# A change to a kernel

A Trainium2 kernel in Tile. Each change is traced through the code before it is run; then its result is given, and at the end why.

## The inputs

From the reference program:

~~~python
D_MODEL = 1024
BATCH = 1
SEQ = 512
DEPTH = 2
GRID_W = 64
CTX_LEN = 256
N_MIXERS = 2
BLK = 128
WINDOW = 128
ROPE_BASE = 10000.0
EPS = 1e-6
NEG_INF = -1e30
A_HEADS = 16
A_KV_HEADS = 4
A_GROUP = A_HEADS // A_KV_HEADS
A_HEAD_DIM = 64
A_WIDTH = A_HEADS * A_HEAD_DIM
A_KV_WIDTH = A_KV_HEADS * A_HEAD_DIM
A_IN = A_WIDTH + 2 * A_KV_WIDTH + A_WIDTH
B_HEADS = 16
B_NOPE = 64
B_ROPE = 32
B_V = 64
B_Q_RANK = 256
B_KV_RANK = 128
B_WIDTH = B_HEADS * B_V
B_IN = B_Q_RANK + B_KV_RANK + B_ROPE + B_WIDTH
CHUNK = 64
HEAD_DIM = 64
ROPE_THETA = 10000.0
A_Q_HEADS = (D_MODEL // 2) // HEAD_DIM
A_KV_HEADS_2 = A_Q_HEADS // 4
A_WINDOW = 128
A_PREV_CHUNKS = A_WINDOW // CHUNK
B_KEY_DIM = 128
B_VAL_DIM = 128
B_HEADS_2 = (D_MODEL // 2) // B_VAL_DIM
B_BLOCK = 32
C_HEADS = D_MODEL // HEAD_DIM
C_PREV_CHUNKS = 8
REL_CLIP = 128
D_FF = 2816
CONV_WIDTH = 3
A_Q_DIM = A_Q_HEADS * HEAD_DIM
A_KV_DIM = A_KV_HEADS_2 * HEAD_DIM
B_QK_DIM = B_HEADS_2 * B_KEY_DIM
ODD_IN = 3 * C_DIM
def setup_inputs(seed=0):
    out = dict(first_inputs(seed))
    for name, value in second_inputs(seed + 1).items():
        if name != "x":
            out[name + "_2"] = value
    return out
def setup_inputs(seed=0):
    import zlib
    import numpy as np
    out = dict(_drawn_inputs(seed))
    spreads = {}
    factors = {'norm_g_0': 4.621,
     'a_sinks_0': 8.0,
     'norm_g_1': 7.003,
     'b_q_norm_1': 8.0,
     'b_kv_norm_1': 4.59,
     'even_sinks_2': 8.0,
     'hgrn_norm_w_2': 3.477,
     'ffn_conv_b_2': 3.54}
    for name, (base, spread) in spreads.items():
        noise = np.random.default_rng([zlib.crc32(name.encode()), seed]).standard_normal(out[name].shape)
        drawn = base * np.exp(spread * noise) if base else spread * noise
        out[name] = __import__('jax').numpy.asarray(drawn.astype(out[name].dtype))
    for name, factor in factors.items():
        out[name] = (out[name] * factor).astype(out[name].dtype)
    return out
~~~

## The kernel

This version passes the check below. Parts that the changes do not touch are left out, as marked.

~~~python
from contextlib import ExitStack
import numpy as np
import concourse.bass as bass
import concourse.tile as tile
from concourse import mybir
F32 = mybir.dt.float32
F32R = mybir.dt.float32r
BF16 = mybir.dt.bfloat16
I32 = mybir.dt.int32
AF = mybir.ActivationFunctionType
ALU = mybir.AluOpType
AX = mybir.AxisListType
PSUM = bass.MemoryType.PSUM
P = 128
D = 1024
S = 512
C = 256
EPS = 1e-6
NF = 22
BIG = 1e30
COLS = {}
def _col_layout():
    if COLS:
        return
    o = 0
    for n, w in (("ng0", 8), ("ng1", 8), ("bq", 2), ("bkv", 1), ("n00", 8), ("n02", 8), ("n10", 8),
                 ("n12", 8), ("cw0", 66), ("cw1", 66), ("cb0", 22), ("cb1", 22), ("lb0", 4), ("lb1", 4),
                 ("gn", 4)):
        COLS[n] = (o, w)
        o += w
    COLS["_n"] = o
_col_layout()
def _tiles(w, groups):
    kc = w.shape[0] // P
    w3 = w.reshape(kc, P, w.shape[1])
    return np.stack([np.ascontiguousarray(w3[:, :, g].transpose(1, 0, 2)).reshape(P, -1) for g in groups])
def _nat(w, ksub, cols):
    kc, n = w.shape[0] // P, w.shape[1]
    w3 = w.reshape(kc, P, n)
    out = []
    for c in range(0, n, cols):
        for k in range(0, kc, ksub):
            out.append(np.ascontiguousarray(w3[k:k + ksub, :, c:c + cols].transpose(1, 0, 2)).reshape(P, -1))
    return np.stack(out)
def _cols(v):
    return np.ascontiguousarray(v.reshape(-1, P).T)
def _axial(rot):
    row = np.repeat(np.arange(S // 64), 64).astype(np.float32)
    col = np.tile(np.arange(64), S // 64).astype(np.float32)
    nf = rot // 4
    inv = (np.float32(10000.0) ** (-np.arange(nf, dtype=np.float32) / np.float32(nf))).astype(np.float32)
    ar, ac = row[:, None] * inv, col[:, None] * inv
    ang = np.concatenate([ar, ar, ac, ac], -1).astype(np.float32)
    return np.cos(ang).astype(np.float32), np.sin(ang).astype(np.float32)
# ... lines 55 to 67 left out
def _consts():
# ... lines 69 to 76 left out
    c["rope_a"] = np.concatenate([np.tile(ca.T, (2, 1)), np.tile(sa.T, (2, 1))], 1)
    c["rot_a"] = _rotmat(64, True, 2)
    cb, sb = _axial(32)
    c["rope_b"] = np.concatenate([np.tile(cb.T, (4, 1)), np.tile(sb.T, (4, 1))], 1)
# ... lines 81 to 87 left out
    c["rope_e"] = np.concatenate([np.tile(ce.T, (4, 1)), np.tile(se.T, (4, 1))], 1)
    c["rot_e"] = _rotmat(64, False, 2)
    q, k = np.arange(P)[:, None], np.arange(P)[None, :]
    z = np.zeros((P, P), np.float32)
    pv = np.where(k >= q, 0.0, BIG).astype(np.float32)
    nx = np.where(k <= q, 0.0, BIG).astype(np.float32)
    c["mask_a"] = np.concatenate([z, z, pv, z, nx, z, z, z, nx], 1).astype(ml_dtypes.bfloat16)
    k2 = np.arange(2 * P)[None, :]
    bad = ((q < 64) & (k2 >= 192)) | ((q >= 64) & (k2 < 64))
# ... lines 97 to 99 left out
def _layout(x):
# ... lines 101 to 150 left out
    a["o_o"] = _nat(f("odd_w_out_2")[0], 2, 512)
    tab = f("odd_rel_bias_2")[0]
    a["o_bias"] = np.concatenate([tab[:, 1:], np.repeat(tab[:, -1:], 640 - 256, 1)], 1)
    for l in (0, 1):
        w = f("ffn_w_up_2")[l]
# ... lines 156 to 176 left out
def blk(x, b):
    if isinstance(x, tuple):
        x, b = x[b // 2], b % 2
    return x[:, b * P:(b + 1) * P]
def run(g):
    for _ in g:
        pass
def chain(*gs):
    for g in gs:
        yield from g
def mix(*gs):
    gs = [g for g in gs if g is not None]
    live = list(gs)
# ... lines 190 to 199 left out
def merge(*gs):
    run(mix(*gs))
class Prog:
    def __init__(self, tc, I, out, dbg=None, stop=None):
        self.tc, self.nc, self.I, self.out = tc, tc.nc, I, out
        self._dbg, self.stop = dbg, stop
        self.n = 0
    def nm(self, s):
        self.n += 1
        return f"{s}_{self.n}"
    def dbg(self, name, ap):
        if self._dbg is not None and name in self._dbg:
            self.nc.sync.dma_start(self._dbg[name], ap)
    def t(self, pool, shape, dt, tag, bufs=None):
        return pool.tile(shape, dt, name=self.nm(tag), tag=tag, bufs=bufs)
    def act(self, out, in_, func=AF.Identity, **kw):
        self.nc.scalar.activation(out, in_, func, **kw)
    def mm(self, out, l, r, start, stop, **kw):
        self.nc.tensor.matmul(out, l, r, start=start, stop=stop, **kw)
    def wchunk(self, src, n=1024, ext=None):
        nc = self.nc
        hp, hb = (self.wp, self.wb[1]) if ext is None else (ext, 1)
        raw = self.t(self.wp, [P, 1024], F32, "raw", self.wb[0])
        nc.sync.dma_start(raw[:, :n], src)
        H = self.t(hp, [P, 1024], F32R, "wH", hb)
        L = self.t(hp, [P, 1024], F32R, "wL", hb)
        self.act(H[:, :n], raw[:, :n])
        nc.vector.tensor_sub(L[:, :n], raw[:, :n], H[:, :n].bitcast(F32))
        return H, L
    def bcast(self, ap, pool, n, tag, bufs=1):
        tl = self.t(pool, [P, n], F32, tag, bufs)
        self.nc.sync.dma_start(tl, ap.partition_broadcast(P))
        return tl
    def gemm_T(self, W, toks, off=0, kc=8):
        H, L = W
        for k in range(kc):
            st = slice(off + k * P, off + (k + 1) * P)
            for j, (w, hl) in enumerate(((H, 0), (H, 1), (L, 0))):
                for X, n, ps in toks:
                    self.mm(ps, w[:, st], X[hl][k][:, :n], start=(k == 0 and j == 0), stop=(k == kc - 1 and j == 2))
                yield
    def rstd(self, ms, n=1):
        r = self.t(self.sm, [P, n], F32, f"rstd{n}", 6)
        self.nc.gpsimd.tensor_tensor(r, ms, self.c_mh[:, :n] if n <= 4 else self.c_mh512[:, :n], op=ALU.pow)
        return r
    def ms_row(self, x, scale=1.0 / 32.0):
        j = self.t(self.np_, [P, D], F32, "xhat", self.nb)
        ss = self.t(self.sm, [P, 1], F32, "ss", 6)
        self.act(j, x, AF.Square, scale=scale, accum_out=ss)
        self.nc.vector.tensor_scalar(ss, ss, EPS, None, op0=ALU.add)
        return self.rstd(ss), j
    def norm_T(self, x, X, b, ps, acol, bcol=None):
# ... lines 252 to 254 left out
        for g in range(2):
# ... lines 256 to 259 left out
            for kk in range(4):
                k = 4 * g + kk
                H, L = X[0][k][:, b * P:(b + 1) * P], X[1][k][:, b * P:(b + 1) * P]
                if bcol is None:
                    self.act(H, tp[:, kk, :], scale=acol[:, k:k + 1])
                    nc.vector.scalar_tensor_tensor(L, tp[:, kk, :], acol[:, k:k + 1], H.bitcast(F32),
                                                   op0=ALU.mult, op1=ALU.subtract)
# ... lines 267 to 272 left out
    def out_proj(self, W, nch, X, nblk, ps, consume, wl=None, order=None):
        for g in range(2):
            tail = min(4, nch)
            pst = [None] * nblk
            def emit(b, i, HL):
                if pst[b] is None:
                    pst[b] = self.t(ps, [P, 512], F32, "mm", 6)
                for kk in range(2):
                    k = 2 * i + kk
                    ws = slice(kk * 512, kk * 512 + 512)
                    for j, (hl, w) in enumerate(((0, 0), (0, 1), (1, 0))):
                        self.mm(pst[b], blk(X[hl][k], b), HL[w][:, ws], start=(k == 0 and j == 0),
                                stop=(k == 2 * nch - 1 and j == 2))
            for i in range(nch - tail):
                HL = self.wchunk(W[g * nch + i])
# ... lines 288 to 294 left out
    def ada_prep(self):
        nc = self.nc
        cc = self.t(self.cp, [16, P], F32, "cc", 1)
        nc.sync.dma_start(cc, self.I["cc"])
        th = self.t(self.cp, [16, P], F32, "cth", 1)
        self.act(th, cc, AF.Tanh, scale=0.5)
        nc.vector.tensor_scalar(cc, cc, 0.5, None, op0=ALU.mult)
        nc.vector.scalar_tensor_tensor(th, th, 1.0, cc, op0=ALU.add, op1=ALU.mult)
        return th
    def ada_stat(self, th, ps):
        nc = self.nc
        tp = self.t(ps, [P, 512], F32, "tp")
        nc.tensor.transpose(tp[:, :16], th, self.ident[:16, :16])
        st = self.t(self.cp, [P, 8, P], F32R, "adast", 1)
        nc.vector.memset(st.bitcast(F32), 0.0)
        v = tp[:, :16].rearrange("p (j k) -> p j k", j=2)
        for j in range(2):
            H, L = st[:, :, 64 * j], st[:, :, 64 * j + 32]
            self.act(H, v[:, j])
            nc.vector.tensor_sub(L, v[:, j], H.bitcast(F32))
        self.adast = st
    def ada_chunk(self, l, c, ps, pool, yb=3):
        pm = self.t(ps, [P, 512], F32, "mm", 6)
        for i in range(4):
            HL = self.wchunk(self.I[f"ada{l}"][c * 4 + i])
            for kk in range(2):
                k = 2 * i + kk
                for w in range(2):
                    self.mm(pm, self.adast[:, k, :], HL[w][:, kk * 512:kk * 512 + 512],
                            start=(k == 0 and w == 0), stop=(k == 7 and w == 1))
        A = self.t(pool, [P, 512], F32, "y", yb)
        self.act(A, pm)
        br = self.t(pool, [1, 512], F32, "y", yb)
        self.nc.sync.dma_start(br, self.I[f"adab{l}"][c:c + 1, :])
        return A, br
    def ada_cols(self, l, ps, pool):
        nc = self.nc
        tp = self.t(ps, [P, 512], F32, "tp")
        sel2 = self.sel.rearrange("p (j m) -> p j m", j=2)[:, :, 0]
        for c in range(4):
            A, br = self.ada_chunk(l, c, ps, pool)
            for f in range(4):
                m = 4 * c + f
                self.mm(tp[:, 2 * m:2 * m + 2], A[:, f * P:(f + 1) * P], sel2, start=True, stop=False)
                self.mm(tp[:, 2 * m:2 * m + 2], br[:, f * P:(f + 1) * P], self.ones[0:1, 0:2], start=False, stop=True)
        o, w = COLS[f"ng{l}"]
        g = self.cols[:, o:o + w]
        v = tp[:, :32].rearrange("p (s k j) -> p s k j", s=2, j=2)
        a = self.t(self.cp, [P, 2, 8], F32, f"ada_a{l}", 1)
        b = self.t(self.cp, [P, 2, 8], F32, f"ada_b{l}", 1)
        for j in range(2):
            nc.vector.scalar_tensor_tensor(a[:, j], v[:, 1, :, j], 1.0, g, op0=ALU.add, op1=ALU.mult)
            nc.vector.tensor_copy(b[:, j], v[:, 0, :, j])
        return a, b
    def ada_gates(self, l, ps, pool, gates):
        for c in range(2):
            A, br = self.ada_chunk(l, 4 + c, ps, pool)
            for j, gt in enumerate(gates):
                pm = self.t(ps, [P, 512], F32, "mm", 6)
                self.mm(pm, self.sel[:, j * P:(j + 1) * P], A, start=True, stop=False)
                self.mm(pm, self.ones[0:1, :], br, start=False, stop=True)
                self.act(gt[c], pm)
    def rope(self, ps_q, psp, pool, tab, rot):
        nc = self.nc
        qs = self.t(pool, [P, S], F32, "tmp", 3)
        self.act(qs, ps_q)
        pr = self.t(psp, [P, 512], F32, "tp")
        self.mm(pr, rot, qs, start=True, stop=True)
        t2 = self.t(pool, [P, S], F32, "tmp", 3)
        nc.vector.tensor_mul(t2, pr, tab[:, S:])
        nc.vector.tensor_mul(qs, qs, tab[:, :S])
        nc.vector.tensor_add(qs, qs, t2)
        return qs
    def split(self, H, L, src, scale=None):
        if scale is None:
            self.act(H, src)
            self.nc.vector.tensor_sub(L, src, H.bitcast(F32))
        else:
            self.act(H, src, scale=scale)
            self.nc.vector.scalar_tensor_tensor(L, src, scale, H.bitcast(F32), op0=ALU.mult, op1=ALU.subtract)
    def dcopy(self, out, in_):
        self.nc.sync.dma_start(out.bitcast(F32), in_.bitcast(F32))
    def o_sum(self, ps, n, dst, pool):
        t = self.t(pool, [P, 512], F32, "tmp", 3)
        self.act(t[0:64, :n], ps[64:128, :n])
        self.nc.vector.tensor_add(dst, ps[0:64, :n], t[0:64, :n])
    def silu_gate(self, ps_g, n, dst, pool):
        nc = self.nc
        th = self.t(pool, [P, 512], F32, "tmp", 3)
        self.act(th[:, :n], ps_g, AF.Tanh, scale=0.5)
        nc.vector.scalar_tensor_tensor(th[:, :n], th[:, :n], 1.0, ps_g, op0=ALU.add, op1=ALU.mult)
        nc.vector.scalar_tensor_tensor(dst, dst, 0.5, th[:, :n], op0=ALU.mult, op1=ALU.mult)
    def res_gate(self, xs, gate, pool, after):
        nc = self.nc
        def consume(g, b, ps):
            sl = slice(g * 512, g * 512 + 512)
            t = self.t(pool, [P, 512], F32, "y", 3)
            nc.vector.tensor_mul(t, ps, gate(b)[g])
            nc.vector.tensor_add(xs[b][:, sl], xs[b][:, sl], t)
            if g == 1:
                after(b)
        return consume
    def res_norm(self, xs, nw, pool, after):
        nc = self.nc
        hold = {}
        def consume(g, b, ps):
            sl = slice(g * 512, g * 512 + 512)
            if g == 0:
                hold[b] = [self.t(self.sm, [P, 2], F32, "ss2", 5)]
            ss = hold[b][0]
            y = self.t(pool, [P, 512], F32, "y", 6)
            self.act(y, ps, AF.Square, scale=1.0 / 32.0, accum_out=ss[:, g:g + 1])
            nc.vector.tensor_mul(y, ps, nw[:, sl])
            hold[b].append(y)
# ... lines 409 to 417 left out
    def colv(self, n):
        o, w = COLS[n]
        return self.cols[:, o:o + w]
    def split_o(self, OT, pool, OC=None):
        n = S if OC is None else C + S
        H, L = [], []
        for k in range(8):
            h = self.t(pool, [P, n], F32R, f"oH{k}", 1)
            l = self.t(pool, [P, n], F32R, f"oL{k}", 1)
            if OC is not None:
                self.split(h[:, :C], l[:, :C], OC[k])
            self.split(h[:, n - S:], l[:, n - S:], OT[k])
            H.append(h)
            L.append(l)
        return H, L
    def newX(self):
        return ([self.t(self.gp, [P, S], F32R, f"XH{k}", 1) for k in range(8)],
                [self.t(self.gp, [P, S], F32R, f"XL{k}", 1) for k in range(8)])
    def newO(self):
        return [self.t(self.op, [P, S], F32, f"OT{k}", 1) for k in range(8)]
    def oslot(self, k, dt=F32R):
        return self.t(self.op, [P, C], dt, f"OC{k}", 1)
    def pool(self, es, name, side="left"):
        return es.enter_context(self.tc.tile_pool(name=name, bufs=1, reuse_waits="tile", side=side))
    def psum(self, es, name):
        return es.enter_context(self.tc.tile_pool(name=name, bufs=2, space=PSUM, reuse_waits="tile"))
    def block1(self):
        nc, tc, I = self.nc, self.tc, self.I
        with ExitStack() as eb, ExitStack() as es:
# ... lines 447 to 466 left out
            OT, OC = self.newO(), [self.oslot(k, F32) for k in range(8)]
# ... lines 468 to 476 left out
            with ExitStack() as e2:
                tmp, ps = self.pool(e2, "A2"), self.psum(e2, "A2p")
                self.np_ = tmp
                OX = self.split_o(OT, tmp, OC)
# ... lines 481 to 489 left out
                def after(b):
                    if b < 2:
                        self.norm_T(xs[b], Xc, b, ps, a[:, 1], b_[:, 1])
                    else:
                        self.norm_T(xs[b], X, b - 2, ps, a[:, 0], b_[:, 0])
# ... lines 495 to 499 left out
            OT = self.newO()
# ... lines 501 to 505 left out
        with ExitStack() as e2:
            tmp, ps = self.pool(e2, "B2"), self.psum(e2, "B2p")
            self.np_ = tmp
            OX = self.split_o(OT, tmp)
# ... lines 510 to 514 left out
            def after(b):
                r, _ = self.ms_row(self.x[b])
                nc.vector.scalar_tensor_tensor(self.x[b], self.x[b], r, fg, op0=ALU.mult, op1=ALU.mult)
                self.norm_T(self.x[b], X, b, ps, self.colv("n00"))
# ... lines 519 to 522 left out
    def attn_a(self, X, Xc, OT, OC, pool, ps):
        nc, I = self.nc, self.I
        rope = self.t(pool, [P, 2 * S], F32, "rope", 1)
        nc.scalar.dma_start(rope, I["rope_a"])
        rot = self.t(pool, [P, P], F32, "rot", 1)
        nc.scalar.dma_start(rot, I["rot_a"])
        mask = self.t(pool, [P, 9 * P], BF16, "mask", 1)
        nc.scalar.dma_start(mask, I["mask_a"])
# ... lines 531 to 533 left out
        V = [self.t(pool, [P, 4, P], F32R, f"V{b}", 1) for b in range(6)]
        K, Q = {}, {}
        def toks():
            px = self.t(ps, [P, 512], F32, "pj", 2)
            pc = self.t(ps, [P, 512], F32, "pj", 2)
            return px, pc, [(X, S, px), (Xc, C, pc[:, :C])]
        def g_v():
            HL = [self.wchunk(I["a_v"][i]) for i in range(2)]
            for b in range(6):
                src, bb = (Xc, b) if b < 2 else (X, b - 2)
                pm = self.t(ps, [P, 512], F32, "pj", 2)
                for k in range(8):
                    for j, (hl, w) in enumerate(((0, 0), (0, 1), (1, 0))):
                        self.mm(pm[:, :256], src[hl][k][:, bb * P:(bb + 1) * P],
                                HL[k // 4][w][:, (k % 4) * 256:(k % 4) * 256 + 256],
                                start=(k == 0 and j == 0), stop=(k == 7 and j == 2))
                    yield
                pv = pm[:, :256].rearrange("p (h d) -> p h d", h=4)
                self.split(V[b][:, :, 0:64], V[b][:, :, 64:128], pv)
        def g_k(pr):
            W = self.wchunk(I["a_k"][pr])
            px, pc, tk = toks()
            yield from self.gemm_T(W, tk)
            kf = self.rope(px, ps, pool, rope, rot)
            kH = self.t(pool, [P, 768], F32R, "tH", 1)
            kL = self.t(pool, [P, 768], F32R, "tL", 1)
            self.split(kH[:, :C], kL[:, :C], pc[:, :C])
            self.split(kH[:, C:], kL[:, C:], kf)
            for e in range(2):
                k2 = self.t(pool, [P, 2, 768], F32R, "K", 2)
                for i, src in enumerate((kH, kL)):
                    for hf in range(2):
                        self.dcopy(k2[64 * hf:64 * hf + 64, i, :], src[64 * e:64 * e + 64, :])
                K[2 * pr + e] = k2
            yield
        def g_q(t):
            W = self.wchunk(I["a_q"][t])
            px, pc, tk = toks()
            yield from self.gemm_T(W, tk)
            qf = self.rope(px, ps, pool, rope, rot)
            qH = self.t(pool, [P, 768], F32R, "tH", 1)
            qL = self.t(pool, [P, 768], F32R, "tL", 1)
            self.split(qH[:, :C], qL[:, :C], pc[:, :C], -0.125)
            self.split(qH[:, C:], qL[:, C:], qf, -0.125)
            for e in range(2):
# ... lines 579 to 583 left out
        def g_g(t):
            W = self.wchunk(I["a_g"][t])
            px, pc, tk = toks()
            yield from self.gemm_T(W, tk)
            self.silu_gate(pc[:, :C], C, OC[t], pool)
            self.silu_gate(px, S, OT[t], pool)
            yield
        def head(n):
            t, e = n // 2, n % 2
            kv = 2 * (t // 4) + e
            h = kv * 4 + t % 4
            return self.head_a(Q[n], K[kv], V, kv, h, OT[t], OC[t], 64 * e, sink, nsink, mask, pool, ps)
# ... lines 596 to 609 left out
        merge(s2, g_g(7))
    def small_soft(self, nm, l, sinkcol, n):
        nc = self.nc
        if sinkcol is not None:
            es = self.t(self.sm, [P, 4], F32, "es", 3)
            self.act(es[:, :n], nm[:, :n], AF.Exp, bias=sinkcol)
            nc.vector.tensor_add(l[:, :n], l[:, :n], es[:, :n])
        r = self.t(self.sm, [P, 4], F32, "rl", 3)
        nc.vector.reciprocal(r[:, :n], l[:, :n])
        return r
    def scale(self, i, x, r):
        if i % 2:
            self.nc.vector.tensor_scalar(x, x, r, None, op0=ALU.mult)
        else:
            self.act(x, x, scale=r)
    def pt_pair(self, pool, tag, bufs):
        return (self.t(pool, [P, 512], F32R, tag + "H", bufs), self.t(pool, [P, 512], F32R, tag + "L", bufs))
    def head_a(self, Q, K, V, kv, h, OT, OC, p0, sink, nsink, mask, pool, ps):
        nc = self.nc
        sc, ns = sink[:, h:h + 1], nsink[:, h:h + 1]
        st = {}
        def scores(n):
            st["nmc"] = nmc = self.t(self.sm, [P, 4], F32, "nm", 6)
            st["lc"] = lc = self.t(self.sm, [P, 4], F32, "l", 6)
            Sp = self.t(ps, [P, 512], F32, "S", 3)
# ... lines 635 to 638 left out
            nc.vector.tensor_scalar(nmc[:, :2], nmc[:, :2], ns, None, op0=ALU.min)
            st["Pc"] = Pt = self.t(pool, [P, 640], F32, "P", 8)
            for i in range(2):
                self.act(Pt[:, i * C:(i + 1) * C], Sp[:, i * C:(i + 1) * C], AF.Exp, scale=-1.0,
                         bias=nmc[:, i:i + 1], accum_out=lc[:, i:i + 1])
            yield
            st["nm"] = nm = self.t(self.sm, [P, 4], F32, "nm", 6)
            st["l"] = l = self.t(self.sm, [P, 4], F32, "l", 6)
            st["P"] = []
            for i in range(4):
                q = Q[:, C + i * P:C + (i + 1) * P]
                lo, hi = max(0, i - 1), min(3, i + 1)
                nl = (hi - lo + 1) * P
                Pt = self.t(pool, [P, 640], F32, "P", 8)
                kw = lambda w: K[:, w, C + lo * P:C + lo * P + nl]
                if i == 0 or i == 3:
# ... lines 655 to 663 left out
                    mo = 5 if i == 0 else 0
                    nc.vector.tensor_tensor_reduce(out=Pt[:, :512], in0=Sp, in1=mask[:, mo * P:(mo + 4) * P],
                                                   scale=1.0, scalar=ns, op0=ALU.add, op1=ALU.min,
                                                   accum_out=nm[:, i:i + 1])
                    n_ = 512
                else:
# ... lines 670 to 672 left out
                    nmt = self.t(self.sm, [P, 1], F32, "nmt", 4)
                    nc.vector.tensor_tensor_reduce(out=Pt[:, :C], in0=Sc[:, :C], in1=mask[:, 0:C],
                                                   scale=1.0, scalar=ns, op0=ALU.add, op1=ALU.min, accum_out=nmt)
                    Sl = self.t(ps, [P, 512], F32, "S", 3)
                    for w in range(2):
                        self.mm(Sl[:, :nl], q, kw(w), start=w == 0, stop=w == 1)
                    nc.vector.tensor_tensor_reduce(out=Pt[:, C:C + nl], in0=Sl[:, :nl], in1=mask[:, 2 * P:5 * P],
                                                   scale=1.0, scalar=nmt, op0=ALU.add, op1=ALU.min,
                                                   accum_out=nm[:, i:i + 1])
                    n_ = C + nl
                self.act(Pt[:, :n_], Pt[:, :n_], AF.Exp, scale=-1.0, bias=nm[:, i:i + 1], accum_out=l[:, i:i + 1])
                st["P"].append((Pt, n_))
                yield
        def values():
            Pt = st["Pc"]
            r = self.small_soft(st["nmc"], st["lc"], sc, 2)
            for i in range(2):
                self.scale(i, Pt[:, i * C:(i + 1) * C], r[:, i:i + 1])
            tp = self.t(ps, [P, 512], F32, "tp")
            for j in range(2):
                for i in range(2):
                    nc.tensor.transpose(tp[:, (2 * j + i) * P:(2 * j + i + 1) * P],
                                        Pt[:, (2 * i + j) * P:(2 * i + j + 1) * P], self.ident)
            PT = self.pt_pair(pool, "PT", 4)
            self.split(PT[0], PT[1], tp)
            yield
            po = self.t(ps, [P, 512], F32, "po", 1)
            for n in range(4):
                self.mm(po[:, :C], V[n // 2][:, kv, :], PT[n % 2][:, n // 2 * C:(n // 2 + 1) * C],
                        start=n == 0, stop=n == 3)
            self.o_sum(po, C, OC[p0:p0 + 64], pool)
            yield
            Ps = st["P"]
            r = self.small_soft(st["nm"], st["l"], sc, 4)
            for i, (Pt, n_) in enumerate(Ps):
                self.scale(i, Pt[:, :n_], r[:, i:i + 1])
            po = self.t(ps, [P, 512], F32, "po", 1)
            for kb in range(6):
                if kb < 2:
                    qs, at = range(4), lambda i: kb
                else:
                    b = kb - 2
                    qs, at = range(max(0, b - 1), min(3, b + 1) + 1), lambda i: 2 + b - max(0, i - 1)
                tp = self.t(ps, [P, 512], F32, "tp")
                i0, nn = qs[0], len(qs) * P
                for i in qs:
                    nc.tensor.transpose(tp[:, (i - i0) * P:(i - i0 + 1) * P],
                                        Ps[i][0][:, at(i) * P:(at(i) + 1) * P], self.ident)
                PT = self.pt_pair(pool, "PT", 4)
                self.split(PT[0][:, :nn], PT[1][:, :nn], tp[:, :nn])
                for w in range(2):
                    self.mm(po[:, i0 * P:i0 * P + nn], V[kb][:, kv, :], PT[w][:, :nn],
                            start=(kb == 0 and w == 0), stop=(kb == 5 and w == 1))
                yield
            self.o_sum(po, S, OT[p0:p0 + 64], pool)
        return scores(0), values()
    def attn_b(self, X, Xc, OT, bp, es_xc):
        nc, I = self.nc, self.I
# ... lines 731 to 736 left out
        with ExitStack() as es:
            tmp, ps = self.pool(es, "B0"), self.psum(es, "B0p")
            tab = self.t(tmp, [P, 4, 2, 32], F32, "tabkr", 1)
            nc.scalar.dma_start(tab.rearrange("p b s d -> p (b s d)"), I["rope_kr"])
            HLs = [self.wchunk(I["b_c"][i], 832, tmp if i == 3 else None) for i in range(4)]
            for b in range(6):
                src, bb, o = (Xc, b, 256) if b < 2 else (X, b - 2, 0)
                pm = self.t(ps, [P, 512], F32, "mm", 6)
                for k in range(8):
                    for j, (hl, w) in enumerate(((0, 0), (0, 1), (1, 0))):
                        self.mm(pm[:, o:416], src[hl][k][:, bb * P:(bb + 1) * P],
                                HLs[k // 2][w][:, (k % 2) * 416 + o:(k % 2) * 416 + 416],
# ... lines 749 to 753 left out
                if b >= 2:
                    self.act(xh[:, 0:256], pm[:, 0:256], AF.Square, scale=1.0 / 16.0, accum_out=ms[:, 0:1])
                    nc.vector.tensor_scalar(ms[:, 0:1], ms[:, 0:1], EPS, None, op0=ALU.add)
                    r = self.rstd(ms, 2)
                    nc.vector.tensor_scalar(xh[:, 0:256], pm[:, 0:256], r[:, 0:1], None, op0=ALU.mult)
                    r = r[:, 1:2]
                    rot = self.t(self.sm, [P, 32], F32, "krr", 2)
                    v4 = lambda a: a.rearrange("p (a b c) -> p a b c", a=2, b=2)
                    pk, sn = v4(pm[:, 384:416]), v4(tab[:, bb, 1])
                    for z in range(2):
                        nc.vector.tensor_mul(v4(rot)[:, :, z], pk[:, :, 1 - z], sn[:, :, z])
                    nc.vector.tensor_mul(xh[:, 384:416], pm[:, 384:416], tab[:, bb, 0])
                    nc.vector.tensor_add(xh[:, 384:416], xh[:, 384:416], rot)
                else:
                    r = self.rstd(ms[:, 1:2])
                    nc.vector.tensor_copy(xh[:, 384:416], pm[:, 384:416])
                nc.vector.tensor_scalar(xh[:, 256:384], pm[:, 256:384], r, None, op0=ALU.mult)
                tp = self.t(ps, [P, 4, P], F32, "tp")
                for k in range(0 if b >= 2 else 2, 3):
                    nc.tensor.transpose(tp[:, k, :], xh[:, k * P:(k + 1) * P], self.ident)
                nc.tensor.transpose(tp[0:32, 3, :], xh[:, 384:416], self.ident)
                if b >= 2:
                    for k in range(2):
                        self.split(cqH[k][:, bb * P:(bb + 1) * P], cqL[k][:, bb * P:(bb + 1) * P], tp[:, k, :], bq[:, k:k + 1])
                sl = slice(bb * P, (bb + 1) * P)
                if b < 2:
                    self.split(kcH[:, sl], kcL[:, sl], tp[:, 2, :], bkv)
                else:
                    self.split(kvH[:, sl], kvL[:, sl], tp[:, 2, :], bkv)
                sl = slice(b % 2 * P, (b % 2 + 1) * P)
                self.split(kr[0][b // 2][0:32, sl], kr[1][b // 2][0:32, sl], tp[0:32, 3, :])
            for t in range(8):
                W = self.wchunk(I["b_g"][t])
                pg = self.t(ps, [P, 512], F32, "mm", 6)
                run(self.gemm_T(W, [(X, S, pg)]))
                self.act(OT[t], pg, AF.Tanh, scale=0.5)
                nc.vector.scalar_tensor_tensor(OT[t], OT[t], 1.0, pg, op0=ALU.add, op1=ALU.mult)
        es_xc.close()
        with ExitStack() as es:
            pool, ps = self.pool(es, "B3"), self.psum(es, "B3p")
            rope = self.t(pool, [P, 2 * S], F32, "rope", 1)
            nc.scalar.dma_start(rope, I["rope_b"])
            rot = self.t(pool, [P, P], F32, "rot", 1)
            nc.scalar.dma_start(rot, I["rot_b"])
            sc = -float(96.0 ** -0.5)
            Q, K, V = {}, {}, {}
            WK = self.wchunk(I["b_uk"])
            cq = (cqH, cqL)
            kvx = ([kvH], [kvL])
            kvc = ([kcH], [kcL])
            def g_qk(t):
                g, e = t // 2, t % 2
                if e == 0:
                    V["q"] = self.wchunk(I["b_uq"][g], 768)
                    pj = self.t(ps, [P, 512], F32, "pj", 1)
                    yield from self.gemm_T(V["q"], [(cq, S, pj)], 0, 2)
                    qr = self.rope(pj, ps, pool, rope, rot)
                    V["r"] = self.xslot(4)
                    self.split(*V["r"], qr, sc)
                    yield
                hs = [2 * t, 2 * t + 1]
                pj = self.t(ps, [P, 512], F32, "pj", 1)
                yield from self.gemm_T(V["q"], [(cq, S, pj)], 256 * (1 + e), 2)
                tq = self.xslot(5)
                self.split(*tq, pj, sc)
                yield
                for j, h in enumerate(hs):
                    Q[h] = [self.t(pool, [P, S], F32R, f"Q{i}", 3) for i in range(2)]
                    for i in range(2):
                        self.dcopy(Q[h][i][0:64, :], tq[i][64 * j:64 * j + 64, :])
                        self.dcopy(Q[h][i][64:96, :], V["r"][i][32 * (h % 4):32 * (h % 4) + 32, :])
                px = self.t(ps, [P, 512], F32, "pj", 1)
                yield from self.gemm_T(WK, [(kvx, S, px)], 128 * t, 1)
                xk, ck = self.xslot(6), self.xslot(7)
                self.split(xk[0], xk[1], px)
                pc = self.t(ps, [P, 512], F32, "pj", 1)
                yield from self.gemm_T(WK, [(kvc, C, pc[:, :C])], 128 * t, 1)
                self.split(ck[0][:, :C], ck[1][:, :C], pc[:, :C])
                for j, h in enumerate(hs):
                    K[h] = [self.t(pool, [P, C + S], F32R, f"K{i}", 3) for i in range(2)]
                    for i in range(2):
                        self.dcopy(K[h][i][0:64, :C], ck[i][64 * j:64 * j + 64, :C])
                        self.dcopy(K[h][i][0:64, C:], xk[i][64 * j:64 * j + 64, :])
                        for z in range(3):
                            self.dcopy(K[h][i][64:96, z * C:(z + 1) * C], kr[i][z][0:32, :])
                yield
            def g_v(g):
                if g == 0:
                    V["w"] = self.wchunk(I["b_uv"])
                H, L = V["w"]
                V[g] = []
                for b in range(6):
                    pv = self.t(ps, [P, 512], F32, "pj", 1)
                    lH, lL, bb = (kcH, kcL, b) if b < 2 else (kvH, kvL, b - 2)
                    for n, (l, w) in enumerate(((lH, H), (lH, L), (lL, H))):
                        self.mm(pv[:, :256], l[:, bb * P:(bb + 1) * P], w[:, g * 256:(g + 1) * 256], start=n == 0, stop=n == 2)
                    vb = self.t(pool, [P, 4, P], F32R, "V", 8)
                    p3 = pv[:, :256].rearrange("p (h d) -> p h d", h=4)
                    self.split(vb[:, :, 0:64], vb[:, :, 64:128], p3)
                    V[g].append(vb)
                    yield
            run(g_v(0))
            run(g_qk(0))
            s2 = None
            for h in range(16):
                s1, nxt = self.head_b(Q[h], K[h], V, h, OT[h // 2], pool, ps)
                fill = [g_qk(h // 2 + 1)] if h % 2 == 0 and h < 14 else []
                if h % 4 == 2 and h < 14:
                    fill.append(g_v(h // 4 + 1))
                merge(s1, s2, chain(*fill))
                s2 = nxt
            merge(s2)
    def head_b(self, Q, K, V, h, OT, pool, ps):
        nc = self.nc
        st = {"P": []}
        p0 = 64 * (h % 2)
        def scores():
            st["nm"] = nm = self.t(self.sm, [P, 4], F32, "nm", 6)
            st["l"] = l = self.t(self.sm, [P, 4], F32, "l", 6)
            for i in range(4):
                Sp = self.t(ps, [P, 2, 512], F32, "S2", 2)
                qs = slice(i * P, (i + 1) * P)
                for f in range(2):
                    ks = slice(f * 384, f * 384 + 384)
                    for n, (a, b) in enumerate(((0, 0), (0, 1), (1, 0))):
                        self.mm(Sp[:, f, :384], Q[a][0:96, qs], K[b][0:96, ks], start=n == 0, stop=n == 2)
                nc.vector.tensor_reduce(nm[:, i:i + 1], Sp[:, :, :384], axis=AX.XY, op=ALU.min)
                Pt = self.t(pool, [P, 768], F32, "P", 7)
                self.act(Pt.rearrange("p (f k) -> p f k", f=2), Sp[:, :, :384], AF.Exp, scale=-1.0,
                         bias=nm[:, i:i + 1], accum_out=l[:, i:i + 1])
                st["P"].append(Pt)
                yield
        def values():
            Ps = st["P"]
            r = self.small_soft(st["nm"], st["l"], None, 4)
            for i, Pt in enumerate(Ps):
                self.scale(i, Pt, r[:, i:i + 1])
            po = self.t(ps, [P, 512], F32, "po", 1)
            for kb in range(6):
                tp = self.t(ps, [P, 512], F32, "tp")
                for i in range(4):
                    nc.tensor.transpose(tp[:, i * P:(i + 1) * P], Ps[i][:, kb * P:(kb + 1) * P], self.ident)
                PT = self.pt_x()
                self.split(PT[0], PT[1], tp)
                for w in range(2):
                    self.mm(po, V[h // 4][kb][:, h % 4, :], PT[w], start=(kb == 0 and w == 0), stop=(kb == 5 and w == 1))
                yield
            t = self.t(pool, [P, 512], F32, "tmp", 3)
            self.act(t[0:64], po[64:128])
            o = self.t(pool, [P, 512], F32, "tmp", 3)
            nc.vector.tensor_add(o[p0:p0 + 64], po[0:64], t[0:64])
            nc.vector.scalar_tensor_tensor(OT[p0:p0 + 64], o[p0:p0 + 64], 0.5, OT[p0:p0 + 64], op0=ALU.mult, op1=ALU.mult)
        return scores(), values()
    def mixer_end(self, OT, W, nw, pre, tag, dbgname):
        with ExitStack() as es:
            tmp, ps = self.pool(es, tag), self.psum(es, tag + "p")
            self.np_ = tmp
            OX = self.split_o(OT, tmp)
            nwt = self.bcast(nw, tmp, D, "nw")
            self.X = X = self.newX()
            acol = self.colv(pre)
            self.out_proj(W, 4, OX, 4, ps,
                          self.res_norm(self.x, nwt, tmp, lambda b: self.norm_T(self.x[b], X, b, ps, acol)))
    def ffn(self, l, pre):
        nc, I = self.nc, self.I
        X = self.X
        cw, cb = self.colv(f"cw{l}"), self.colv(f"cb{l}")
        with ExitStack() as es:
            tmp, ps = self.pool(es, f"F{l}"), self.psum(es, f"F{l}p")
            self.np_ = tmp
            HH, HL = [], []
            oc = [self.t(self.op, [P, S], F32R, f"OT{k}", 1) for k in range(8)]
            for m in range(NF):
                pu, pv = self.t(ps, [P, 512], F32, "mm", 6), self.t(ps, [P, 512], F32, "mm", 6)
                run(self.gemm_T(self.wchunk(I[f"up{l}"][2 * m]), [(X, S, pu)]))
                run(self.gemm_T(self.wchunk(I[f"up{l}"][2 * m + 1]), [(X, S, pv)]))
                w = lambda j: cw[:, j * NF + m:j * NF + m + 1]
                c = self.t(tmp, [P, S], F32, "y", 6)
                self.act(c, pu, scale=w(2), bias=cb[:, m:m + 1])
                nc.vector.scalar_tensor_tensor(c[:, 1:], pu[:, :S - 1], w(1), c[:, 1:], op0=ALU.mult, op1=ALU.add)
                nc.vector.scalar_tensor_tensor(c[:, 2:], pu[:, :S - 2], w(0), c[:, 2:], op0=ALU.mult, op1=ALU.add)
                self.act(c, c, AF.Gelu)
                nc.vector.tensor_mul(c, c, pv)
                if m < 4:
                    h, lo = oc[2 * m], oc[2 * m + 1]
# ... lines 939 to 952 left out
                def after(b):
                    nc.sync.dma_start(self.out[b * P:(b + 1) * P], self.x[b])
# ... lines 955 to 957 left out
                def after(b):
                    self.norm_T(self.x[b], Xn, b, ps, acol)
            self.out_proj(I[f"dn{l}"], 11, (HH, HL), 4, ps, self.res_norm(self.x, nwt, tmp, after))
    def even(self):
        nc, I = self.nc, self.I
        X = self.X
        OT = self.newO()
        with ExitStack() as es:
            pool, ps = self.pool(es, "E"), self.psum(es, "Ep")
            ld = lambda n, shape, dt=F32: self.load(pool, n, shape, dt)
            rope, rot = ld("rope_e", [P, 2 * S]), ld("rot_e", [P, P])
            mask, mh = ld("mask_e", [P, 2 * P]), ld("mask_h", [P, P], I32)
            sink = self.bcast(I["e_sink"], pool, 8, "sink")
# ... lines 971 to 973 left out
            nc.vector.tensor_sub(lb[:, 0], self.colv("lb0"), self.colv("lb1"))
            self.act(lb[:, 0], lb[:, 0], AF.Tanh, scale=0.5)
            nc.vector.tensor_scalar(lb[:, 0], lb[:, 0], 0.5, 0.5, op0=ALU.mult, op1=ALU.add)
            nc.vector.tensor_scalar(lb[:, 2], lb[:, 0], -0.5, 0.5, op0=ALU.mult, op1=ALU.add)
# ... lines 978 to 983 left out
            K, Q, V, F, I_ = [], {}, [], {}, []
            def proj(W):
                pj = self.t(ps, [P, 512], F32, "pj", 2)
                yield from self.gemm_T(self.wchunk(W), [(X, S, pj)])
                return pj
            def g_k():
                pj = yield from proj(I["e_ka"][0])
                kf = self.rope(pj, ps, pool, rope, rot)
                tH, tL = self.t(pool, [P, S], F32R, "tH", 1), self.t(pool, [P, S], F32R, "tL", 1)
                self.split(tH, tL, kf)
                for e in range(2):
                    k2 = self.t(pool, [P, 2, S], F32R, f"K{e}", 1)
                    for i, src in enumerate((tH, tL)):
                        for hf in range(2):
                            self.dcopy(k2[64 * hf:64 * hf + 64, i, :], src[64 * e:64 * e + 64, :])
                    K.append(k2)
                yield
            def g_v():
                pj = yield from proj(I["e_va"][0])
                vt = self.t(pool, [P, S], F32, "tmp", 3)
                self.act(vt, pj)
                tp = self.t(ps, [P, 512], F32, "tp")
                for b in range(4):
# ... lines 1007 to 1013 left out
            def g_q(t):
                pj = yield from proj(I["e_qa"][t])
                qf = self.rope(pj, ps, pool, rope, rot)
                tH, tL = self.t(pool, [P, S], F32R, "tH", 1), self.t(pool, [P, S], F32R, "tL", 1)
                self.split(tH, tL, qf, -0.125)
                for e in range(2):
                    q2 = self.t(pool, [P, S], F32R, "Q", 3)
                    self.dcopy(q2[0:64, :], tH[64 * e:64 * e + 64, :])
                    self.dcopy(q2[64:128, :], tL[64 * e:64 * e + 64, :])
                    Q[2 * t + e] = q2
                yield
            def g_attn():
                yield from g_k()
                yield from g_v()
                yield from g_q(0)
                s2 = None
                for h in range(8):
                    t = h // 2
                    s1, nxt = self.head_e(Q[h], K[t // 2], V, t // 2, h, OT[t], 64 * (h % 2), sink, nsink, mask, pool, ps)
                    yield from mix(s1, s2, g_q(t + 1) if h % 2 == 0 and t < 3 else None)
                    s2 = nxt
                yield from s2
            def g_f(h):
                pj = yield from proj(I["e_fb"][h])
                f = F[h] = self.t(pool, [P, S], F32, f"f{h}", 1)
                self.act(f, pj, AF.Tanh, scale=0.5)
                nc.vector.tensor_scalar(f, f, lb[:, 2, h:h + 1], lb[:, 1, h:h + 1], op0=ALU.mult, op1=ALU.add)
                yield
            def g_i():
                HLs = [self.wchunk(I["e_ib"][i], ext=pool if i == 3 else None) for i in range(4)]
                for b in range(4):
                    pm = self.t(ps, [P, 512], F32, "pj", 2)
                    for k in range(8):
                        for j, (hl, w) in enumerate(((0, 0), (0, 1), (1, 0))):
                            self.mm(pm, X[hl][k][:, b * P:(b + 1) * P], HLs[k // 2][w][:, (k % 2) * 512:(k % 2) * 512 + 512],
                                    start=(k == 0 and j == 0), stop=(k == 7 and j == 2))
# ... lines 1050 to 1054 left out
            def g_h(h):
# ... lines 1056 to 1071 left out
                self.act(v16(e1), cm[:, :, 16:48], AF.Exp)
                self.act(v16(kd), cm[:, :, 16:48], AF.Exp, scale=-1.0)
                nc.vector.tensor_sub(v16(ke), cm[:, :, 47:48].to_broadcast([P, 16, 32]), cm[:, :, 16:48])
                self.act(ke, ke, AF.Exp)
# ... lines 1076 to 1087 left out
                U = self.t(pool, [P, 4, 4, P], F32, "U", 1)
# ... lines 1089 to 1131 left out
            def g_g(h):
                pg = yield from proj(I["e_gb"][h])
                self.silu_gate(pg, S, OT[4 + h], pool)
                yield
# ... lines 1136 to 1146 left out
    def head_e(self, Q, K, V, kv, h, OT, p0, sink, nsink, mask, pool, ps):
        nc = self.nc
        sc, ns = sink[:, h:h + 1], nsink[:, h:h + 1]
        st = {"P": []}
        def scores():
            st["nm"] = nm = self.t(self.sm, [P, 4], F32, "nm", 6)
            st["l"] = l = self.t(self.sm, [P, 4], F32, "l", 6)
            for i in range(4):
# ... lines 1155 to 1157 left out
                for w in range(2):
                    self.mm(Sp[:, :n], Q[:, i * P:(i + 1) * P], K[:, w, lo * P:lo * P + n], start=w == 0, stop=w == 1)
                Pt = self.oslot((4 * h + i) % 8, F32)
                nc.vector.tensor_tensor_reduce(out=Pt[:, :n], in0=Sp[:, :n], in1=mask[:, 2 * P - n:], scale=1.0, scalar=ns,
                                               op0=ALU.add, op1=ALU.min, accum_out=nm[:, i:i + 1])
                self.act(Pt[:, :n], Pt[:, :n], AF.Exp, scale=-1.0, bias=nm[:, i:i + 1], accum_out=l[:, i:i + 1])
                st["P"].append((Pt, n))
                yield
        def values():
            Ps = st["P"]
            r = self.small_soft(st["nm"], st["l"], sc, 4)
            for i, (Pt, n) in enumerate(Ps):
                nc.vector.tensor_scalar(Pt[:, :n], Pt[:, :n], r[:, i:i + 1], None, op0=ALU.mult)
            po = self.t(ps, [P, 512], F32, "po", 1)
            for g in range(2):
                tp = self.t(ps, [P, 512], F32, "tp")
                z = 0
                at = []
                for kb in (2 * g, 2 * g + 1):
                    qs = [i for i in (kb, kb + 1) if i < 4]
                    at.append((kb, z, len(qs) * P))
                    for i in qs:
                        pos = kb - max(0, i - 1)
                        nc.tensor.transpose(tp[:, z:z + P], Ps[i][0][:, pos * P:(pos + 1) * P], self.ident)
                        z += P
                PT = self.pt_pair(pool, "PT", 2)
                self.split(PT[0][:, :z], PT[1][:, :z], tp[:, :z])
                for kb, o, n in at:
                    for w in range(2):
                        self.mm(po[:, kb * P:kb * P + n], V[kb][:, kv, :], PT[w][:, o:o + n],
                                start=(kb == 0 and w == 0), stop=(kb == 3 and w == 1), skip_group_check=True)
                yield
            self.o_sum(po, S, OT[p0:p0 + 64], pool)
        return scores(), values()
    def odd(self):
        nc, I = self.nc, self.I
        X = self.X
        OT = self.newO()
        with ExitStack() as es:
            pool, ps = self.pool(es, "O"), self.psum(es, "Op")
            Q, K, V = {}, {}, {}
            def proj(W):
                pj = self.t(ps, [P, 512], F32, "pj", 2)
                yield from self.gemm_T(self.wchunk(W), [(X, S, pj)])
                return pj
            def g_qk(t):
                for nme, dst, dup in (("o_q", Q, False), ("o_k", K, True)):
                    pj = yield from proj(I[nme][t])
                    tH, tL = self.t(pool, [P, S], F32R, "tH", 1), self.t(pool, [P, S], F32R, "tL", 1)
                    self.split(tH, tL, pj, None if dup else 0.125)
                    for e in range(2):
                        if dup:
                            k2 = self.t(pool, [P, 2, S], F32R, "K", 3)
                            for i, src in enumerate((tH, tL)):
                                for hf in range(2):
                                    self.dcopy(k2[64 * hf:64 * hf + 64, i, :], src[64 * e:64 * e + 64, :])
# ... lines 1214 to 1220 left out
            def g_v(g):
                HL = [self.wchunk(I["o_v"][2 * g + i]) for i in range(2)]
# ... lines 1223 to 1235 left out
            def head(h):
                R = self.t(pool, [P, S], F32, "R", 2)
                b = I["o_bias"]
                src = bass.AP(tensor=b.tensor, offset=b.offset + h * 640, ap=[[1, P], [1, S]])
                nc.sync.dma_start(R, src)
                nc.gpsimd.memset(R[0:64, 0:64], -BIG)
                return self.head_o(Q[h], K[h], V, h, OT[h // 2], 64 * (h % 2), R, pool, ps)
# ... lines 1243 to 1258 left out
    def head_o(self, Q, K, V, h, OT, p0, R, pool, ps):
        nc = self.nc
        st = {"P": []}
# ... lines 1262 to 1278 left out
        def values():
            Ps = st["P"]
            r = self.small_soft(None, st["l"], None, 4)
            for i, (Pt, n) in enumerate(Ps):
                nc.vector.tensor_scalar(Pt[:, :n], Pt[:, :n], r[:, i:i + 1], None, op0=ALU.mult)
            po = self.t(ps, [P, 512], F32, "po", 1)
            for kb in range(4):
                tp = self.t(ps, [P, 512], F32, "tp")
                n = (4 - kb) * P
                for i in range(kb, 4):
                    nc.tensor.transpose(tp[:, (i - kb) * P:(i - kb + 1) * P], Ps[i][0][:, kb * P:(kb + 1) * P], self.ident)
                PT = self.pt_pair(pool, "PT", 3)
                self.split(PT[0][:, :n], PT[1][:, :n], tp[:, :n])
                for w in range(2):
                    self.mm(po[:, kb * P:], V[h // 4][kb][:, h % 4, :], PT[w][:, :n],
                            start=(kb == 0 and w == 0), stop=(kb == 3 and w == 1))
                yield
            self.o_sum(po, S, OT[p0:p0 + 64], pool)
        return scores(), values()
    def load(self, pool, name, shape, dt):
        tl = self.t(pool, shape, dt, name, 1)
        self.nc.scalar.dma_start(tl, self.I[name])
        return tl
    def xslot(self, k):
        return self.t(self.gp, [P, S], F32R, f"XH{k}", 1), self.t(self.gp, [P, S], F32R, f"XL{k}", 1)
    def pt_x(self):
        k = self.ptn = (getattr(self, "ptn", -1) + 1) % 4
        return self.xslot(k)
    def build(self):
        nc, tc, I = self.nc, self.tc, self.I
        with ExitStack() as glob:
# ... lines 1310 to 1312 left out
            self.wp = glob.enter_context(tc.tile_pool(name="w", bufs=1))
            self.cp = glob.enter_context(tc.tile_pool(name="const", bufs=1))
            self.gp = glob.enter_context(tc.tile_pool(name="X", bufs=1))
            self.sm = glob.enter_context(tc.tile_pool(name="small", bufs=1))
# ... lines 1317 to 1343 left out
_SHAPE = (S, D)
def kernel(**inputs):
    import concourse.bacc as bacc
    from concourse.bass_utils import run_bass_kernel_spmd
    arrays = _layout(inputs)
    nc = bacc.Bacc("TRN2", target_bir_lowering=False, num_devices=1)
    I = {k: nc.dram_tensor("in_" + k, v.shape, mybir.dt.from_np(v.dtype), kind="ExternalInput").ap()
         for k, v in arrays.items()}
    out = nc.dram_tensor("out", _SHAPE, F32, kind="ExternalOutput").ap()
    with tile.TileContext(nc) as tc:
        Prog(tc, I, out).build()
    r = run_bass_kernel_spmd(nc, [{"in_" + k: v for k, v in arrays.items()}], core_ids=[0])
    return r.results[0]["out"].reshape(1, S, D)
~~~

## The check

Each version is built for the chip and then run in the instruction-level simulator with its race detector on. The run must end, and the outputs must be finite and agree with the reference within bounds. A version can fail by a data race, a semaphore race, a deadlock, NaN or inf, wrong values, a read of memory that it has not written, or a refusal by the build. The simulator fills memory that was never written with NaN and refuses most reads of bytes that still belong to an earlier tile. Tile gives a tile its slot at its first write; tiles of one tag take their slots in the order in which the code first writes them, while other ready work may be reordered; a deadlock over slots is found when the kernel is built. The race detector takes semaphore waits and drains, with what follows from them, as order. Queue order serves between TensorE's matmuls and transposes, except in the row-tile case below; on another engine it does not order a compute instruction's write after an earlier compute instruction's read, whatever the distance. It also counts as data races, when nothing orders them, two engines on one PSUM bank and 32-partition quadrant, reads included; two matmuls from different row tiles of one tiling mode into one bank and quadrant; and two Pool instructions in which different Q7 cores both read or both write the same 16 partitions, the cores being counted from each operand's start partition. A wait on an engine's compute instruction covers its earlier compute instructions. Most reads of SBUF or PSUM bytes last written under another tensor's name are refused, padding included.

## Change 1, to the kernel above

~~~diff
--- before.py
+++ after.py
@@ -354,11 +354,11 @@
                 self.mm(pm, self.sel[:, j * P:(j + 1) * P], A, start=True, stop=False)
                 self.mm(pm, self.ones[0:1, :], br, start=False, stop=True)
                 self.act(gt[c], pm)
-    def rope(self, ps_q, psp, pool, tab, rot):
+    def rope(self, ps_q, psp, pool, tab, rot, tpb=None):
         nc = self.nc
         qs = self.t(pool, [P, S], F32, "tmp", 3)
         self.act(qs, ps_q)
-        pr = self.t(psp, [P, 512], F32, "tp")
+        pr = self.t(psp, [P, 512], F32, "tp", tpb)
         self.mm(pr, rot, qs, start=True, stop=True)
         t2 = self.t(pool, [P, S], F32, "tmp", 3)
         nc.vector.tensor_mul(t2, pr, tab[:, S:])
@@ -805,14 +805,14 @@
                 g, e = t // 2, t % 2
                 if e == 0:
                     V["q"] = self.wchunk(I["b_uq"][g], 768)
-                    pj = self.t(ps, [P, 512], F32, "pj", 1)
+                    pj = self.t(ps, [P, 512], F32, "tp", 3)
                     yield from self.gemm_T(V["q"], [(cq, S, pj)], 0, 2)
-                    qr = self.rope(pj, ps, pool, rope, rot)
+                    qr = self.rope(pj, ps, pool, rope, rot, 3)
                     V["r"] = self.xslot(4)
                     self.split(*V["r"], qr, sc)
                     yield
                 hs = [2 * t, 2 * t + 1]
-                pj = self.t(ps, [P, 512], F32, "pj", 1)
+                pj = self.t(ps, [P, 512], F32, "tp", 3)
                 yield from self.gemm_T(V["q"], [(cq, S, pj)], 256 * (1 + e), 2)
                 tq = self.xslot(5)
                 self.split(*tq, pj, sc)
@@ -822,11 +822,11 @@
                     for i in range(2):
                         self.dcopy(Q[h][i][0:64, :], tq[i][64 * j:64 * j + 64, :])
                         self.dcopy(Q[h][i][64:96, :], V["r"][i][32 * (h % 4):32 * (h % 4) + 32, :])
-                px = self.t(ps, [P, 512], F32, "pj", 1)
+                px = self.t(ps, [P, 512], F32, "tp", 3)
                 yield from self.gemm_T(WK, [(kvx, S, px)], 128 * t, 1)
                 xk, ck = self.xslot(6), self.xslot(7)
                 self.split(xk[0], xk[1], px)
-                pc = self.t(ps, [P, 512], F32, "pj", 1)
+                pc = self.t(ps, [P, 512], F32, "tp", 3)
                 yield from self.gemm_T(WK, [(kvc, C, pc[:, :C])], 128 * t, 1)
                 self.split(ck[0][:, :C], ck[1][:, :C], pc[:, :C])
                 for j, h in enumerate(hs):
@@ -843,7 +843,7 @@
                 H, L = V["w"]
                 V[g] = []
                 for b in range(6):
-                    pv = self.t(ps, [P, 512], F32, "pj", 1)
+                    pv = self.t(ps, [P, 512], F32, "tp", 3)
                     lH, lL, bb = (kcH, kcL, b) if b < 2 else (kvH, kvL, b - 2)
                     for n, (l, w) in enumerate(((lH, H), (lH, L), (lL, H))):
                         self.mm(pv[:, :256], l[:, bb * P:(bb + 1) * P], w[:, g * 256:(g + 1) * 256], start=n == 0, stop=n == 2)
@@ -890,7 +890,7 @@
                 self.scale(i, Pt, r[:, i:i + 1])
             po = self.t(ps, [P, 512], F32, "po", 1)
             for kb in range(6):
-                tp = self.t(ps, [P, 512], F32, "tp")
+                tp = self.t(ps, [P, 512], F32, "tp", 3)
                 for i in range(4):
                     nc.tensor.transpose(tp[:, i * P:(i + 1) * P], Ps[i][:, kb * P:(kb + 1) * P], self.ident)
                 PT = self.pt_x()
~~~

### Trace

1. The diff in order.
- `rope` gains `tpb=None`; the `pr` tile, tag "tp", takes `tpb` as its buffer count.
- `g_qk`, rank projection: `pj` moves from tag "pj" (1) to tag "tp" (3), and `rope` gets 3.
- `g_qk`, second `pj`: "pj" (1) to "tp" (3).
- `g_qk`, `px` and `pc`: "pj" (1) to "tp" (3).
- `g_v`: `pv` moves from "pj" (1) to "tp" (3).
- `head_b` `values`: `tp` goes from the default 2 to 3.
Shapes stay [P, 512] F32, one bank each. No index or explicit semaphore changes.

2. Bank count of pool "B3p". Before: pj 1, tp 2, S2 2 x 2 = 4, po 1, which is 8 banks. After: tp 3, S2 4, po 1, again 8. Does any "pj" tile survive in B3? The five printed uses (two `pj`, `px`, `pc`, `pv`) are all changed. Every "tp" request there now says 3. The Trainium skill's PSUM page gives 8 banks per partition, so the space fits.

3. Other callers of `rope` (attn_a and even) pass no `tpb`, so `self.t` receives `bufs=None` exactly as its default did. Nothing changes there.

4. Unwritten bytes. `pc` is written in `pc[:, :C]` and read in `pc[:, :C]`. `pv` is written and read in `[:, :256]`. `px`, both `pj` tiles and `pr` are written and read over all 512 columns. `tp` gets four transposes of 128 columns and is read whole. No stale column is read.

5. Can the long-lived `pj` starve the transposes? `gemm_T` yields while `pj` is open, so `values` may take "tp" tiles in between. During `g_qk` the open tiles in code order are one of `pj`/`px`/`pc` and one `tp`. `pr` comes after `self.act(qs, ps_q)`, the last read of `pj`, so that pair does not need two slots for long. Slots come from a free pool, so two tiles fit in three slots. `g_qk` alone closes without a cycle.

6. `g_v` needs a separate look, because the reader of `pv` writes another slotted tile: `vb = self.t(pool, [P, 4, P], F32R, "V", 8)` followed by `self.split(vb[:, :, 0:64], vb[:, :, 64:128], p3)`. A `pv` is released only after that split, and the split needs a "V" slot. There are 8 "V" slots and each group takes 6 tiles.

7. First trip: `run(g_v(0))` takes slots 0 to 5 for V[0][0..5]. No "V" slot has to be waited for, so each `pv` is released at once. Then `run(g_qk(0))` produces heads 0 and 1.

8. Main loop, by hand.
- h=0: scores(0), with fill `g_qk(1)`, giving Q and K of heads 2 and 3.
- h=1: scores(1) and values(0), no fill.
- h=2: scores(2), values(1) and `chain(g_qk(2), g_v(1))`.
- h=3: scores(3) and values(2).
- h=4: scores(4), values(3) and `g_qk(3)`.
Each `merge` runs its generators to the end before the next trip, as `s2` and the next head's tiles require. The body of `mix` is partly left out, but only the interleaving within one merge rests on it.

9. Who reads V[0]? `V[h // 4][kb][:, h % 4, :]` for h = 0, 1, 2, 3. So V[0][kb] is live until the values of head 3, traced at h=4. `g_v(1)` is traced at h=2.

10. `g_v(1)` tile by tile.
- b=0: vb takes "V" slot 6; pv is released.
- b=1: vb takes slot 7; pv is released.
- b=2: the ninth "V" tile since B3 began. All 8 slots are held: six by V[0], two by V[1][0..1]. Its split must wait until head 3 has read one V[0] tile.
- b=3, 4, 5: the same, each waiting for one more V[0] tile.
Thus four `pv` tiles depend on matmuls of values(3).

11. Was that safe before? `pv` of b=2 held the single "pj" bank, and the `pv` of b=3 waited behind it. Heads 2 and 3 have Q and K from `g_qk(1)`, and head 4's come from `g_qk(2)`, which is chained ahead of `g_v(1)`. The transposes of values(2) and values(3) used the separate "tp" slots, so head 3 ran, V[0][0] was released, and b=2 drained. The next "pj" user, `g_qk(3)`, feeds heads 6 and 7 only. So the wait on later code resolved itself.

12. After the change, `pv` shares tag "tp" with the transposes. Its matmuls depend on `kcH`/`kvH` and `V["w"]`, which are ready. The `pv` of b=2 takes one "tp" slot and keeps it, b=3 the second and b=4 the third. The `pv` of b=5 finds none. Any "tp" tile of values(1) interleaved here is traced before or between them; it may take its turn and leave, but cannot release a `pv`.

13. Could values(3) get a "tp" slot first? Its tiles are traced at h=4, after all of `g_v(1)` at h=2, and tiles of one tag are first written in code order. They therefore stand behind the `pv` of b=5. Even apart from that last one, the three held slots are freed only by values(3). Reordering of other ready work does not help.

14. The cycle is then: transposes of values(3) wait for a "tp" slot; the slots are held by `pv` tiles of b=2 to 4 (or by some of these plus an interleaved transpose tile stuck behind them); those wait for splits into "V" tiles; those wait for V[0] tiles; those wait for values(3). If an interleaved transpose tile of values(1) follows b=4, it too waits for ever. In either interleaving no exit exists.

15. Remaining places. The `tmp`, "P", "Q", "K" and xslot rotations keep their counts. The matmul operands and start/stop flags are the same, and each `pj`/`px`/`pc`/`pv` group still has its own bank, so no accumulation group is cleared by another.

16. Weighing. Space, shapes and written bytes hold. The one fault is the slot cycle between "tp" (3) and "V" (8) at `g_v(1)`, certain in any interleaving of the h=2 merge. It concerns slots, so it should be met when the kernel is built, before any value is computed. The forecast is a deadlock.

Verdict before the run: it deadlocks (chance of passing: 4 in 100).

### Result

The version deadlocked.

~~~text
DeadlockException: Deadlock detected!
Tile wH_1840_7320 (needed by I-7322, InstActivation from kernel.py::216) is waiting for a slot of tag 'wH' of pool 'w' (bufs=3); all of that tag's slots are held by wH_1545_6250, wH_1548_6256, wH_1657_6647.
Tile raw_2307_9002 (needed by I-9003, InstDMACopy from kernel.py::223) is waiting for a slot of tag 'raw' of pool 'w' (bufs=2); all of that tag's slots are held by raw_1839_7318, raw_2022_7991.
Tile V_1708_6836 (needed by I-6837, InstActivation from kernel.py::216) is waiting for a slot of tag 'V' of pool 'B3' (bufs=8); all of that tag's slots are held by V_1551_6264, V_1553_6271, V_1555_6278, V_1557_6285, V_1559_6292, V_1561_6299, V_1704_6822, V_1706_6829.
Tile tp_1715_6858 (needed by I-6859, InstMatmult from kernel.py::218) is waiting for a slot of tag 'tp' of pool 'B3p' (bufs=3); all of that tag's slots are held by tp_1707_6832, tp_1711_6844, tp_1713_6851.
Tile S2_1759_7020 (needed by I-7021, InstMatmult from kernel.py::218) is waiting for a slot of tag 'S2' of pool 'B3p' (bufs=2); all of that tag's slots are held by S2_1736_6937, S2_1751_6987.
Tile P_1737_6945 (needed by I-6946, InstActivation from kernel.py::216) is waiting for a slot of tag 'P' of pool 'B3' (bufs=7); all of that tag's slots are held by P_1650_6625, P_1661_6664, P_1672_6701, P_1677_6726, P_1720_6875, P_1727_6903, P_1732_6924.
If the tiles on a line above must be live at the same time, raise bufs= for their tag or give some of them another tag.
  line 1353, in kernel: with tile.TileContext(nc) as tc:
~~~

## Trying a fix

Steps 10 to 14 found this: V_1708 is b=2 of `g_v(1)`; tp_1707, tp_1711 and tp_1713 are the held `pv` tiles of b=2 to 4, and tp_1715 is b=5. The repair must trace `g_v(1)` after values(3), within the present eight banks and eight "V" slots.

~~~diff
--- before.py
+++ after.py
@@ -859,7 +859,7 @@
                 s1, nxt = self.head_b(Q[h], K[h], V, h, OT[h // 2], pool, ps)
                 fill = [g_qk(h // 2 + 1)] if h % 2 == 0 and h < 14 else []
-                if h % 4 == 2 and h < 14:
-                    fill.append(g_v(h // 4 + 1))
                 merge(s1, s2, chain(*fill))
+                if h % 4 == 0 and h > 0:
+                    run(g_v(h // 4))
                 s2 = nxt
             merge(s2)
~~~

At h=4, 8 and 12 the merge has traced the old group's last values before `g_v` starts, so a `pv` waits only on transposes ahead of it in "tp". The new group exists before values(4), values(8) and values(12) are traced. Bank and SBUF counts stay. `g_qk` still shares "tp", but its splits need only slots freed by earlier merges. The left-out body of `mix` and a changed schedule leave a small risk. Chance of passing: 88 in 100.

The patched version passed the check.

The run confirms that tracing `g_v` after the merge ends the deadlock; it was not run on a chip. The patch cures the fault and keeps the change, giving up only the interleaving of groups 1 to 3 with a merge. "must trace `g_v(1)` after values(3)" is too strong: the kernel before the change traces it at h=2 and passes, with `pv` in "pj". "waits only on transposes" is false: `g_qk` tiles precede it in "tp" too, and splits wait for "V" slots.

## Why change 1 failed

The deciding rule is given in the check: tiles of one tag are first written in code order. Before the change a stalled `pv` blocked only "pj", which head 3 does not need, so the overlap of V[0] and V[1] was harmless. Tracing `g_v` after the merge puts the transposes that the reads freeing V[0] need ahead of the `pv` tiles in the merged tag.

On a chip. The build stops while the instructions are being ordered, so no program exists and nothing reaches a chip.

The trace in hindsight. Steps 9 to 14 decided it, with step 6 supplying the link from `pv` to its "V" slot. One aside is false: step 14 lets an interleaved transpose tile hold a slot while stuck behind the `pv` tiles. Once such a tile has a slot it drains through `self.split` into its PT tiles and leaves, as step 12 says; only one still waiting for a slot can be stuck. The cycle does not rest on that aside. Step 8 rested on the partly left-out body of `mix`; the holders of "tp" in the message are `pv` tiles alone, so no interleaved transpose tile kept a slot. The patched version passes with `g_qk` still in "tp", which agrees with step 5.

To carry over. When tags of a pool are merged, look for a tile whose last use must wait for a slot in another tag that only later code frees. Then count how many such tiles can pile up ahead of the users of the merged tag which that later code needs.
